# A change to a kernel

A Trainium2 kernel in raw Bass. Each change is traced through the code before it is run; then its result is given, and at the end why.

## The inputs

From the reference program:

~~~python
D_MODEL = 1024
BATCH = 1
SEQ = 1024
DEPTH = 2
DEC_BATCH = 1
DEC_SEQ = 256
PAST_LEN = 128
N_EVEN = (DEPTH + 1) // 2
N_ODD = DEPTH // 2
D_FF = 4 * D_MODEL
EPS = 1e-6
GDN_HEADS = 4
GDN_DK = 128
GDN_DV = 128
GDN_CONV = 5
GDN_CHUNK = 64
GDN_W = GDN_HEADS * GDN_DV
GDN_COLS = 4 * GDN_W + 4 * GDN_HEADS
RWKV_HEADS = 8
RWKV_N = 64
RWKV_W = RWKV_HEADS * RWKV_N
RWKV_DECAY_LORA = 64
RWKV_AAA_LORA = 64
RWKV_GATE_LORA = 128
RWKV_LN_EPS = 64e-5
RWKV_COLS = 3 * RWKV_W + 2 * RWKV_DECAY_LORA + 2 * RWKV_AAA_LORA + RWKV_GATE_LORA
P_EVEN = GDN_COLS + RWKV_COLS
MLA_HEADS = 8
MLA_Q_LORA = 256
MLA_KV_LORA = 128
MLA_NOPE = 128
MLA_ROPE = 64
MLA_V = 128
ROPE_BASE = 10000.0
Q_BLOCK = 128
P_ODD = MLA_Q_LORA + MLA_KV_LORA + MLA_ROPE
kernel_name = 'hybrid_gdn_rwkv7_mla_encoder'
~~~

The reference program's inputs, by name, type and shape:

~~~text
x_prompt: float32 [1, 1024, 1024]
x_sample: float32 [1, 256, 1024]
norm_mix_pre: float32 [2, 1024]
norm_mix_post: float32 [2, 1024]
norm_ffn_pre: float32 [2, 1024]
norm_ffn_post: float32 [2, 1024]
w_ff1: float32 [2, 1024, 4096]
w_ff2: float32 [2, 4096, 1024]
w_in_even: float32 [1, 1024, 3984]
w_out_even: float32 [1, 1024, 1024]
gdn_conv: float32 [1, 5, 1536]
gdn_A_log: float32 [1, 2, 4]
gdn_dt_bias: float32 [1, 2, 4]
gdn_o_norm: float32 [1, 128]
rwkv_mu: float32 [1, 2, 1920]
rwkv_w0: float32 [1, 2, 512]
rwkv_w2: float32 [1, 2, 64, 512]
rwkv_a0: float32 [1, 2, 512]
rwkv_a2: float32 [1, 2, 64, 512]
rwkv_g2: float32 [1, 128, 512]
rwkv_k_k: float32 [1, 512]
rwkv_k_a: float32 [1, 512]
rwkv_r_k: float32 [1, 8, 64]
rwkv_ln_g: float32 [1, 512]
rwkv_ln_b: float32 [1, 512]
w_in_odd: float32 [1, 1024, 448]
mla_q_norm: float32 [1, 256]
mla_w_q_b: float32 [1, 256, 1536]
mla_kv_norm: float32 [1, 128]
mla_w_kv_b: float32 [1, 128, 2048]
w_out_odd: float32 [1, 1024, 1024]
~~~

## The kernel

This version passes the check below. Parts that the changes do not touch are left out, as marked.

~~~python
import math
from contextlib import ExitStack
import numpy as np
import concourse.bass as bass
from concourse import mybir
F32 = mybir.dt.float32
F32R = mybir.dt.float32r
ACT = mybir.ActivationFunctionType
ALU = mybir.AluOpType
AX = mybir.AxisListType
P = 128
D = 1024
KB = D // P
T_PROMPT, T_SAMPLE = 1024, 256
NT = T_PROMPT + T_SAMPLE
TILES = NT // P
# ... lines 17 to 19 left out
GH, GD = 4, 128
GW = GH * GD
RH, RN = 8, 64
RW = RH * RN
RB = RW // P
LN_EPS = 64e-5
GDN_COLS = 4 * GW + 4 * GH
CONV_BLOCKS = 3 * GW // P
RWKV_BLOCKS = 15
# ... lines 29 to 41 left out
class Chain:
    def __init__(self, eng, sem, i=None, per=0, before=0):
        self.eng, self.sem, self.i, self.per, self.before, self.n = eng, sem, i, per, before, 0
    def __call__(self, ins):
        self.n += 1
        ins.then_inc(self.sem, 1)
        self.eng.wait_ge(self.sem, self.n if self.i is None else self.i * self.per + (self.before + self.n))
    def done(self):
        assert self.i is None or self.n == self.per, (self.sem, self.n, self.per)
class Env:
    def __init__(self, nc, stack, tag):
        self.nc, self.stack, self.tag, self.made = nc, stack, tag, []
    def sb(self, name, shape, dtype=F32):
        return self.stack.enter_context(self.nc.sbuf_tensor(f"{self.tag}_{name}", shape, dtype))
    def pair(self, name, shape):
        return [self.sb(f"{name}_{part}", shape, F32R) for part in ("high", "low")]
    def banks(self, n):
        return [self.stack.enter_context(self.nc.psum_tensor(f"{self.tag}_bank{i}", [P, 512], F32)) for i in range(n)]
    def sem(self, name):
        sem = self.sems.enter_context(self.nc.semaphore(f"{self.tag}_{name}"))
        self.made.append(sem)
        return sem
# ... lines 64 to 71 left out
def residual_norm(nc, E, x_src, x_dst, hT, ident, X, g_post, g_pre):
# ... lines 73 to 84 left out
    (gains, eps_set, mix_squares, mix_root, mix_chain, mix_scaled, x_updated, x_squares, x_root, x_chain, h_ready, turned,
     scaled, high_done, low_done, stored, loaded, tick) = (E.sem(n) for n in names)
    n_gains = 16 * (mixed + (g_pre is not None))
    TURNS, TURNS_P = TILES // 2, TILES_P // 2
    with nc.Block() as block:
        @block.sync
        def _(sp):
            def pair_of(view, i):
                return view[:, bass.ds(2 * i, 2), :]
            if mixed:
                sp.dma_start(x_old[:, :, :], pair_of(x_src[0], 0)).then_inc(loaded, 16)
                sp.dma_start(gpost[:, :], g_post.partition_broadcast(P)).then_inc(gains, 16)
# ... lines 97 to 99 left out
            if mixed:
                with sp.Fori(0, TURNS_P - 1) as i:
                    sp.wait_ge(x_updated, 2 * i + 2)
                    sp.dma_start(x_old[:, :, :], pair_of(x_src[0], i + 1)).then_inc(loaded, 16)
                    sp.dma_start(pair_of(x_dst[0], i), pair_of(X, i)).then_inc(stored, 16)
                sp.wait_ge(x_updated, 2 * TURNS_P)
                sp.dma_start(x_old[:, :, :], x_src[1]).then_inc(loaded, 16)
                sp.dma_start(pair_of(x_dst[0], TURNS_P - 1), pair_of(X, TURNS_P - 1)).then_inc(stored, 16)
                sp.wait_ge(x_updated, TILES)
                sp.dma_start(x_dst[1], pair_of(X, TURNS_P)).then_inc(stored, 16)
                sp.wait_ge(stored, 16 * TURNS)
            else:
                sp.dma_start(pair_of(X, 0), pair_of(x_src[0], 0)).then_inc(loaded, 16)
                with sp.Fori(0, TURNS_P - 1) as i:
                    sp.wait_ge(loaded, 16 * i + 16)
                    sp.dma_start(pair_of(X, i + 1), pair_of(x_src[0], i + 1)).then_inc(loaded, 16)
                sp.wait_ge(loaded, 16 * TURNS_P)
                sp.dma_start(pair_of(X, TURNS_P), x_src[1]).then_inc(loaded, 16)
# ... lines 118 to 132 left out
        def _(act):
# ... lines 134 to 143 left out
            def begin(i):
                for j in range(2):
                    if mixed:
                        act.wait_ge(x_updated, 2 * i + j + 1)
                    elif j == 0:
                        act.wait_ge(loaded, 16 * i + 16)
# ... lines 150 to 165 left out
        def _(pool):
            def mixer(i):
                pool.wait_ge(loaded, 16 * i + 16)
                for j in range(2):
# ... lines 170 to 172 left out
                    pool.tensor_tensor(x, x, x_old[:, j:j + 1, :], ALU.add).then_inc(x_updated, 1)
# ... lines 174 to 182 left out
        def _(dve):
# ... lines 184 to 198 left out
            def finish(i):
                for j in range(2):
                    dve.wait_ge(turned, 2 * i + j + 1)
# ... lines 202 to 210 left out
        def _(pe):
            def finish(i):
                for j in range(2):
# ... lines 214 to 216 left out
                    last.then_inc(turned, 1)
            if g_pre is not None:
                in_turns(pe, lambda i: None, lambda i: None, finish)
def in_proj_fm(nc, E, hT, w_in, first_col, turns, dst, weights, conv):
# ... lines 221 to 227 left out
    bank = E.banks(8)
    BANK = (0, 1, 2, 3, 4, 5, 6, 7, 2)
    w_loaded = [E.sem(f"w_loaded{j}") for j in range(3)]
    stored = [E.sem(f"stored{j}") for j in range(3)]
    w_high, w_low, multiplied, copied, taps_done, silu_done, dve_chain, zeroed, taps_loaded, setup_chain = (
        E.sem(n) for n in ("w_high", "w_low", "multiplied", "copied", "taps_done", "silu_done", "dve_chain", "zeroed",
# ... lines 234 to 238 left out
    with nc.Block() as block:
        @block.sync
        def _(sp):
# ... lines 242 to 246 left out
            def store(i, j):
                sp.wait_ge(silu_done if conv else taps_done, 3 * i + j + 1 + (0 if conv else CREDIT))
                blk = dst[bass.ds(i * 3 + j, 1)].rearrange("b p n -> p b n")
                sp.dma_start(blk[:, :, 0:T_PROMPT], mixed[j][:, 0:T_PROMPT].unsqueeze(1)).then_inc(stored[j], 16)
                sp.dma_start(blk[:, :, T_PROMPT:NT], mixed[j][:, T_PROMPT + PAD:SPAN].unsqueeze(1)).then_inc(stored[j], 16)
# ... lines 252 to 260 left out
            for j in range(3):
                sp.wait_ge(stored[j], 32 * (turns + 1))
# ... lines 263 to 309 left out
        def _(dve):
            dve.sem_inc(taps_done, CREDIT)
            for j in range(3):
                dve.memset(padded[j][:, :], 0.0).then_inc(zeroed, 1)
                dve.sem_inc(stored[j], 32)
# ... lines 315 to 322 left out
            with dve.Fori(0, turns) as i:
                link = Chain(dve, dve_chain, i, 3 * (n_taps - 1))
                for j in range(3):
                    dve.wait_ge(copied, 9 * i + 3 * j + 3 + CREDIT)
                    dve.wait_ge(stored[j], 32 * i + 32)
                    b = i * 3 + j
                    out = mixed[j][:, :].unsqueeze(1)
                    for u in range(n_taps):
# ... lines 331 to 336 left out
                        else:
                            dve.scalar_tensor_tensor(out, src, c, out, ALU.mult, ALU.add).then_inc(taps_done, 1)
                link.done()
def in_proj_tm(nc, E, hT, w_in, gates, z_dst):
# ... lines 341 to 344 left out
    bank = E.banks(8)
    w_loaded, w_high, w_low, multiplied, silu_done, ab_done = (
        E.sem(n) for n in ("w_loaded", "w_high", "w_low", "multiplied", "silu_done", "ab_done"))
    stored = [E.sem(f"stored{j}") for j in range(2)]
    with nc.Block() as block:
        @block.sync
        def _(sp):
            sp.dma_start(w_raw[:, :, :], w_in.rearrange("(k p) n -> p k n", p=P)[:, :, 3 * GW:GDN_COLS]).then_inc(w_loaded, 16)
            for t in range(TILES):
                sp.wait_ge(silu_done, t + 1)
                sp.dma_start(z_dst[t], z[t % 2][:, :]).then_inc(stored[t % 2], 16)
            for j in range(2):
                sp.wait_ge(stored[j], 16 * (TILES // 2))
        @block.tensor
        def _(pe):
            for t in range(TILES):
# ... lines 361 to 363 left out
                for half, (c0, n) in enumerate(((0, GW), (GW, n_ab))):
                    for k in range(KB):
                        if t + half == 0:
                            pe.wait_ge(w_low, k + 1)
                        last = product(pe, bank[2 * (t % 4) + half][:, 0:n], both(hT, slice(None), k, slice(t * P, (t + 1) * P)),
                                       both(w, slice(None), k, slice(c0, c0 + n)), k == 0, k == KB - 1)
                last.then_inc(multiplied, 1)
        @block.scalar
        def _(act):
# ... lines 373 to 375 left out
            for t in range(TILES):
                act.wait_ge(multiplied, t + 1)
                if t >= 2:
                    act.wait_ge(stored[t % 2], 16 * (t // 2))
# ... lines 380 to 389 left out
def feed_forward(nc, E, hT, acc, w1, w2):
# ... lines 391 to 396 left out
    w2_sb = E.pair("w2", [P, GB, D])
# ... lines 398 to 400 left out
    bank = E.banks(8)
    w1_loaded, w2_loaded, w1_high, w1_low, w2_high, w2_low, up_product, relu_done, squared, f_high, f_low, down_product, added, zeroed = (
        E.sem(n) for n in ("w1_loaded", "w2_loaded", "w1_high", "w1_low", "w2_high", "w2_low", "up_product", "relu_done",
                           "squared", "f_high", "f_low", "down_product", "added", "zeroed"))
    w1v = w1.rearrange("(k p) n -> p k n", p=P)
    w2v = w2.rearrange("(b p) n -> p b n", p=P)
# ... lines 407 to 409 left out
    with nc.Block() as block:
# ... lines 411 to 420 left out
        def _(pe):
            with pe.Fori(0, GROUPS) as i:
                pe.wait_ge(w1_low, i + 1)
                for u, (q, b) in enumerate(UNITS):
                    t0, n = PIECES[q]
                    pe.wait_ge(relu_done, UP * i + u + 1)
                    for k in range(KB):
                        last = product(pe, bank[u % 4][:, 0:n], both(w1_sb, slice(None), k, slice(b * P, (b + 1) * P)),
                                       both(hT, slice(None), k, slice(t0, t0 + n)), k == 0, k == KB - 1)
                    last.then_inc(up_product, 1)
                pe.wait_ge(w2_low, i + 1)
                for t in range(TILES):
                    if t % 4 == 0:
                        pe.wait_ge(f_low, UP * i + GB * (t // 4 + 1) + 2)
                    for half in range(2):
                        u = 2 * t + half
                        pe.wait_ge(added, DOWN * i + u + 1)
                        for b in range(GB):
                            last = product(pe, bank[4 + u % 4][:, :], both(f, slice(None), b, slice(t * P, (t + 1) * P)),
                                           both(w2_sb, slice(None), b, slice(half * 512, (half + 1) * 512)),
# ... lines 441 to 486 left out
        def _(dve):
# ... lines 488 to 492 left out
            with dve.Fori(0, GROUPS) as i:
                def low(u):
# ... lines 495 to 499 left out
                for u, (q, b) in enumerate(UNITS):
# ... lines 501 to 505 left out
                    if u > 0:
                        low(u - 1)
                low(UP - 1)
                for u in range(DOWN):
                    dve.wait_ge(down_product, DOWN * i + u + 1)
                    a = acc[:, u // 2, (u % 2) * 512:(u % 2 + 1) * 512]
                    dve.tensor_tensor(a, a, bank[4 + u % 4][:, :], ALU.add).then_inc(added, 1)
                dve.wait_ge(added, DOWN * i + DOWN + 4)
def prepare_tokens(nc, E, ins, ident, eps, gates, rates, conv_fm, shift_fm, fm_both, fm_dir, tm_both, tm_dir):
    def two(name, shape):
        return [E.sb(f"{name}_{j}", shape) for j in range(2)]
    qkv = two("qkv", [P, CONV_BLOCKS, P])
    rk = two("rk", [P, RWKV_BLOCKS, P])
    squares = two("squares", [P, 3 * GH, P])
    root = two("root", [NORMS, P])
    fb = two("fb", [P, 3, GH, P])
    fd = [two(f"fd{d}", [P, 2, RB, P]) for d in range(2)]
    tb = two("tb", [P, 5, GW])
    td = [two(f"td{d}", [P, RW]) for d in range(2)]
    a = [two(f"a{d}", [P, RB, P]) for d in range(2)]
    kk_raw, k_a_part, k_rest, r_weighed, rksum = (
        two(n, [P, RB, P]) for n in ("kk_raw", "k_a_part", "k_rest", "r_weighed", "rksum"))
    th, sg = two("th", [P, P]), two("sg", [P, P])
# ... lines 529 to 535 stand in the diff
    excl = [E.sb(f"excl{d}", [P, P]) for d in range(2)]
    a_log, dt = E.sb("a_log", [P, 2 * GH]), E.sb("dt", [P, 2 * GH])
    ra, rb, rc = (E.sb(n, [P, TILES, 2 * GH]) for n in ("ra", "rb", "rc"))
    bank = E.banks(8)
# ... lines 540 to 552 stand in the diff
        return ap.rearrange("p (b n) -> p b n", n=P)
    def fm_vec(v):
        return v.rearrange("(b p) -> p b", p=P)
    def by_tile(ap):
        return ap.rearrange("p (t h) -> p t h", h=GH)
# ... lines 558 to 612 stand in the diff
                    pe.wait_ge(s["normal"], 3 * (n - 2) + 3)
                for k in range(GH):
                    pe.transpose(bank[V_BANK[0]][:, k * P:(k + 1) * P], qkv[j][:, 2 * GH + k, :], ident[:, :])
                for k in range(RB):
                    last = pe.transpose(bank[V_BANK[1]][:, k * P:(k + 1) * P], rk[j][:, 2 * RB + k, :], ident[:, :])
                last.then_inc(s["turned"], 1)
            def a_product(n):
# ... lines 620 to 622 left out
                for d in range(2):
                    for k in range(RB):
                        last = pe.matmul(bank[A_BANK[d]][:, k * P:(k + 1) * P], a2[64 * d:64 * d + 64, k * P:(k + 1) * P],
                                         rk[j][64 * d:64 * d + 64, 13, :], start=True, stop=True)
                last.then_inc(s["a_product"], 1)
            def sums(n):
                pe.wait_ge(s["squared"], 2 * n + 2)
                if n >= 1:
                    pe.wait_ge(s["normal"], 3 * n)
                for b in range(3 * GH):
                    last = pe.matmul(bank[SUMS][0:NORMS, 0:P], norm_cols[:, b, :], squares[n % 2][:, b, :],
                                     start=(b == 0), stop=(b == 3 * GH - 1))
                last.then_inc(s["sums"], 1)
            def gate(n):
                pe.wait_ge(s["low"], 2 * n + 2)
                if n >= 1:
                    pe.wait_ge(s["k_out"], n)
# ... lines 640 to 651 stand in the diff
                for b in (*range(GH, 2 * GH), *range(GH), *range(2 * GH, 3 * GH)):
                    last = pe.matmul(bank[SPREAD[b // GH]][:, (b % GH) * P:(b % GH + 1) * P], norm_rows[:, b, :],
                                     root[n % 2][:, :], start=True, stop=True)
                    if b % GH == GH - 1:
# ... lines 656 to 662 stand in the diff
            def k_turn(n):
                pe.wait_ge(s["normal"], 3 * n + 1)
                pe.wait_ge(s["gate_out"], n + 1)
                for k in range(GH):
                    last = pe.transpose(bank[K_BANK][:, k * P:(k + 1) * P], fb[n % 2][:, 0, k, :], ident[:, :])
                last.then_inc(s["k_turned"], 1)
            pe.wait_ge(s["rate_params"], 16 * 6)
            pe.wait_ge(s["params"], PARAMS)
            for d in range(2):
                pe.wait_ge(s["to_act"], 2 + d)
                g = rates["g"][d][:, :, :].rearrange("p t h -> p (t h)")
                for u, of in enumerate((incl[d], excl[1 - d], ones)):
                    pe.matmul(bank[W_BANK[d]][:, u * P:u * P + N_TH], of[:, :], g, start=True, stop=True).then_inc(s["rate_summed"], 1)
            turn(0)
            a_product(0)
            for n in range(TILES):
                sums(n)
                if n + 1 < TILES:
                    turn(n + 1)
                    a_product(n + 1)
                gate(n)
                if n == 0:
                    pe.wait_ge(s["rate_act_chain"], 11)
                w(n)
                spread(n)
                bonus(n)
                k_turn(n)
        @block.scalar
# ... lines 691 to 697 stand in the diff
                act.activation(th[j][:, :], rk[j][:, 12, :], ACT.Tanh).then_inc(s["low"], 1)
                act.wait_ge(s["from_k"], 4 * n + 1)
                act.activation(squares[j][:, 2 * GH:3 * GH, :], kk_raw[j][:, :, :], ACT.Square).then_inc(s["squared"], 1)
            def v_out(n):
# ... lines 702 to 708 stand in the diff
                j = n % 2
                act.activation(sg[j][:, :], rk[j][:, 14, :], ACT.Sigmoid).then_inc(s["low"], 1)
                act.wait_ge(s["a_product"], n + 1)
                if n >= 2:
                    act.wait_ge(s["bonus_in"], n - 1)
                    act.wait_ge(s["b_out"], 2 * (n - 1))
                for d in range(2):
                    for k in range(RB):
                        last = act.activation(a[d][j][:, k, :], bank[A_BANK[d]][:, k * P:(k + 1) * P], ACT.Sigmoid,
# ... lines 718 to 726 left out
            act.activation(rb[:, :, :], rb[:, :, :], ACT.Ln, bias=ones[:, 0:1]).then_inc(s["to_dve"], 1)
            act.wait_ge(s["to_act"], 3)
            link(act.activation(rc[:, :, :], gates[:, :, 2 * GH:4 * GH], ACT.Exp, scale=-1.0))
            act.activation(rc[:, :, :], rc[:, :, :], ACT.Identity, bias=ones[:, 0:1]).then_inc(s["to_dve"], 1)
            for d in range(2):
                act.wait_ge(s["rate_summed"], 3 * d + 3)
                for u, name in enumerate(("exp_G", "exp_rest", "exp_last")):
                    act.activation(rates[name][d][:, :, :], by_tile(bank[W_BANK[d]][:, u * P:u * P + N_TH]),
                                   ACT.Exp).then_inc(s["rate_act_chain"], 1)
                act.activation(rates["G"][d][:, :, :], by_tile(bank[W_BANK[d]][:, 0:N_TH]), ACT.Copy).then_inc(s["rate_act_chain"], 1)
            squares_qk(0)
            v_out(0)
            sigmoids(0)
            for n in range(TILES):
                j = n % 2
                more = n + 1 < TILES
                act.wait_ge(s["sums"], n + 1)
                act.activation(root[j][:, :], bank[SUMS][0:NORMS, 0:P], ACT.Sqrt, bias=eps[0:NORMS, :]).then_inc(s["rooted"], 1)
# ... lines 745 to 765 stand in the diff
                r, k = rk[j][:, 0:RB, :], rk[j][:, RB:2 * RB, :]
                for dst, src, weight in ((kk_raw, k, k_k), (k_a_part, k, k_a), (k_rest, k, one_ka), (r_weighed, r, r_k)):
                    pool.tensor_tensor(dst[j][:, :, :], src, bc(weight[:, :], P), ALU.mult).then_inc(s["from_k"], 1)
            pool.wait_ge(s["params"], PARAMS)
            pool.wait_ge(s["setup"], 2)
            from_k(0)
            for n in range(TILES):
                j = n % 2
                if n + 1 < TILES:
                    from_k(n + 1)
# ... lines 776 to 782 stand in the diff
        def _(dve):
            dve.memset(eps[:, :], EPS).then_inc(s["setup"], 1)
            dve.wait_ge(s["params"], PARAMS)
            dve.tensor_scalar(one_ka[:, :], k_a[:, :], -1.0, 1.0, ALU.mult, ALU.add).then_inc(s["setup"], 1)
            dve.wait_ge(s["rate_params"], 16 * 6)
            link = Chain(dve, s["rate_chain"])
            link(dve.tensor_tensor(rc[:, :, :], gates[:, :, 0:2 * GH], bcm(dt[:, :], TILES), ALU.add))
# ... lines 790 to 793 left out
            link(dve.tensor_tensor(ra[:, :, :], ra[:, :, :], rb[:, :, :], ALU.add))
# ... lines 795 to 798 left out
            link(dve.reciprocal(rc[:, :, :], rc[:, :, :]))
            for d in range(2):
                link(dve.tensor_copy(rates["beta"][d][:, :, :], rc[:, :, d * GH:(d + 1) * GH]))
                link(dve.tensor_scalar(rates["neg_beta"][d][:, :, :], rc[:, :, d * GH:(d + 1) * GH], -1.0, None, ALU.mult))
            link = Chain(dve, s["dve_chain"])
            for n in range(TILES):
# ... lines 805 to 813 stand in the diff
                    link(dve.tensor_tensor(k_dir, a[d][j][:, :, :], k_a_part[j][:, :, :], ALU.mult))
                    dve.tensor_tensor(k_dir, k_dir, k_rest[j][:, :, :], ALU.add).then_inc(s["k_dir"], 1)
                dve.wait_ge(s["k_dir"], 2 * n + 2)
                if n >= 2:
                    dve.wait_ge(s["bonus_product"], n - 1)
# ... lines 819 to 824 stand in the diff
                dve.scalar_tensor_tensor(fb[j][:, 1, :, :], qkv[j][:, 0:GH, :], GD ** -0.5, blocks(bank[SPREAD[0]][:, :]),
                                         ALU.mult, ALU.mult).then_inc(s["normal"], 1)
                dve.wait_ge(s["spread"], 3 * n + 3)
# ... lines 828 to 833 stand in the diff
                                  ALU.mult).then_inc(s["bonus_out"], 1)
def mix_scopes(nc, phase, dram, ins, acc, gates, ident, conv_fm, shift_fm, z_tm, stop):
    fm_both = dram("fm_both", [TILES, P, 3 * GW])
    fm_dir = [dram(f"fm_dir{d}", [TILES, P, 2 * RW]) for d in range(2)]
    tm_both = dram("tm_both", [TILES, P, 5 * GW])
    tm_dir = [dram(f"tm_dir{d}", [TILES, P, RW]) for d in range(2)]
    with ExitStack() as own:
        def sb(name, shape):
            return own.enter_context(nc.sbuf_tensor(name, shape, F32))
# ... lines 843 to 845 left out
        phase("prepare", prepare_tokens, ins, ident, eps, gates, rates, conv_fm, shift_fm, fm_both, fm_dir, tm_both, tm_dir)
        if stop > 2:
            phase("scan", recurrences, ins, ident, rates, shift_fm, fm_both, fm_dir, tm_both, tm_dir, acc)
        if stop > 3:
            phase("gate", gate_and_project, ins, ident, acc, z_tm, tm_both, ins["w_out_even"][0])
def recurrences(nc, E, ins, ident, rates, shift_fm, fm_both, fm_dir, tm_both, tm_dir, out):
# ... lines 852 to 871 left out
    fb = [E.sb(f"fb{d}", [P, 3, GH, P]) for d in range(2)]
    rr = [E.sb(f"r{d}", [P, RB, P]) for d in range(2)]
    fd = [E.sb(f"fd{d}", [P, 2, RB, P]) for d in range(2)]
    tb = [E.sb(f"tb{d}", [P, 3, GW]) for d in range(2)]
    td = [E.sb(f"td{d}", [P, RW]) for d in range(2)]
    AR = [E.sb(f"AR{d}", [P, RB, 2, P]) for d in range(2)]
    BK = [E.sb(f"BK{d}", [P, 2, RW]) for d in range(2)]
# ... lines 879 to 887 left out
    BT, KT = [f[:, 0, :, :] for f in fd], [f[:, 1, :, :] for f in fd]
# ... lines 889 to 892 left out
    inc_cols = [slice(1, EDGES), slice(0, P)]
    exc_cols = [slice(0, P), slice(1, EDGES)]
# ... lines 895 to 901 left out
    ones = E.sb("ones", [P, P])
# ... lines 903 to 908 left out
    names = ("consts", "cleared", "g_rows", "g_sums", "g_shift", "g_decay", "gram", "gram_used", "w_sums", "w_exp",
             "b_rows", "k_rows", "ar_ready", "turned", "turned_out", "b_pairs", "b_pairs_used", "k_pairs", "k_pairs_used",
# ... lines 911 to 916 left out
    s = {n: E.sem(n) for n in names}
    ar_in = [E.sem(f"ar_in{d}") for d in range(2)]
    dir_in = [E.sem(f"dir_in{d}") for d in range(2)]
    gdn_in = [E.sem(f"gdn_in{d}") for d in range(2)]
    v_in = [E.sem(f"v_in{d}") for d in range(2)]
# ... lines 922 to 962 left out
    with nc.Block() as block:
        @block.sync
        def _(sp):
# ... lines 966 to 970 left out
            sp.dma_start(ones[:, :], ins["c_ones"]).then_inc(s["consts"], 16)
            sp.dma_start(head_cols[:, :], ins["c_head_cols"]).then_inc(s["consts"], 16)
            def load_ar(d, i, o):
                t = tile(d, i, o)
                sp.dma_start(rr[d][:, :, :], shift_fm.rearrange("b p n -> p b n")[:, 0:RB, bass.ds(t * P, P)]).then_inc(ar_in[d], 16)
                sp.dma_start(fb[d][:, 2, :, :].rearrange("p b n -> p (b n)").unsqueeze(1),
                             fm_both[bass.ds(t, 1)].rearrange("o p n -> p o n")[:, :, 2 * GW:3 * GW]).then_inc(ar_in[d], 16)
            def load_dir(d, i, o):
                t = tile(d, i, o)
                sp.dma_start(td[d][:, :].unsqueeze(1), tm_dir[d][bass.ds(t, 1)].rearrange("o p n -> p o n")).then_inc(dir_in[d], 16)
                sp.dma_start(fd[d][:, :, :, :].rearrange("p a b n -> p (a b n)").unsqueeze(1),
                             fm_dir[d][bass.ds(t, 1)].rearrange("o p n -> p o n")).then_inc(dir_in[d], 16)
            def load_gdn(d, i, o):
                t = tile(d, i, o)
                sp.dma_start(tb[d][:, 0:2, :].rearrange("p a n -> p (a n)").unsqueeze(1),
                             tm_both[bass.ds(t, 1)].rearrange("o p n -> p o n")[:, :, 0:2 * GW]).then_inc(gdn_in[d], 16)
                sp.dma_start(fb[d][:, 0:2, :, :].rearrange("p a b n -> p (a b n)").unsqueeze(1),
                             fm_both[bass.ds(t, 1)].rearrange("o p n -> p o n")[:, :, 0:2 * GW]).then_inc(gdn_in[d], 16)
            def load_v(d, i, o):
                t = tile(d, i, o)
                sp.dma_start(tb[d][:, 2, :].unsqueeze(1),
                             tm_both[bass.ds(t, 1)].rearrange("o p n -> p o n")[:, :, 2 * GW:3 * GW]).then_inc(v_in[d], 16)
# ... lines 993 to 1009 left out
        def _(pe):
            pe.wait_ge(s["consts"], CONSTS)
            pe.wait_ge(s["cleared"], 9)
            def g_sums(i, o, d):
                pe.wait_ge(s["g_rows"], nth(2, i, o, d + 1))
                pe.matmul(ps[:, 4 + d, :], ones[:, :], grow[:, :, :], start=True, stop=True).then_inc(s["g_sums"], 1)
# ... lines 1016 to 1055 left out
            def turn(i, n, d, src):
                if n > 0:
                    pe.wait_ge(s["turned_out"], 4 * i + n)
                for k in range(RB):
                    last = pe.transpose(ps[:, 0, k * P:(k + 1) * P], src[d][:, k, :], ident[:, :])
                last.then_inc(s["turned"], 1)
# ... lines 1062 to 1176 left out
            def one_turn(i, more):
# ... lines 1178 to 1201 left out
                pe.wait_ge(s["turned_out"], 4 * i + 4)
# ... lines 1203 to 1286 left out
        def _(act):
# ... lines 1288 to 1316 left out
            def turned(i, n, d, part):
                act.wait_ge(s["turned"], 4 * i + n + 1)
                act.activation(BK[d][:, part, :], ps[:, 0, :], ACT.Copy).then_inc(s["turned_out"], 1)
# ... lines 1320 to 1402 left out
        def _(pool):
# ... lines 1404 to 1417 left out
            def first_inverse_of(i, o, q, per, merged, masked, made):
                pool.tensor_tensor(NTc[q][:, :, :], NTc[q][:, :, :], backward_part[q][:, :, :], ALU.add).then_inc(s[merged], 1)
# ... lines 1420 to 1423 left out
                pool.tensor_tensor(first_inverse[q], first_inverse[q], bcm(ident[:, :], GR), ALU.add).then_inc(s[made], 1)
# ... lines 1425 to 1481 left out
        def _(dve):
            dve.wait_ge(s["consts"], CONSTS)
            dve.wait_ge(s["cleared"], 9)
            def shift(link, i, o, d):
# ... lines 1486 to 1488 left out
                dve.tensor_tensor(decay[d][:, :, :], decay[d][:, :, :], bcm(outside[d][:, :], GH),
                                  ALU.add).then_inc(s["g_shift"], 1)
# ... lines 1491 to 1500 left out
            def gx(i, o, v):
                m = v + 1
                if m < LAST:
                    dve.wait_ge(s["gz_product"], nth(LAST - 1, i, o, m))
                    x = x_halves(0, m)
                    dve.tensor_tensor(x, x, in_halves(heads(ps[:, 2, :]), m), ALU.add).then_inc(s["gx_joined"], 1)
                dve.wait_ge(s["gzt_product"], nth(LAST, i, o, m))
                x = xt_halves(0, m)
                dve.tensor_tensor(x, x, in_halves(heads(ps[:, 3, :]), m), ALU.add).then_inc(s["gxt_joined"], 1)
# ... lines 1510 to 1650 left out
def gate_and_project(nc, E, ins, ident, mix, z_tm, tm_both, w_out):
# ... lines 1652 to 1666 left out
    params, eps_set, centred, squared, summed, rooted, inverse, dve_chain, act_chain, pool_chain, used_g, used_r = (
        E.sem(n) for n in ("params", "eps_set", "centred", "squared", "summed", "rooted", "inverse", "dve_chain",
                           "act_chain", "pool_chain", "used_g", "used_r"))
    w_high, w_low_dve, w_low_pool, turned, high_done, low_done, multiplied, done = (
        E.sem(n) for n in ("w_high", "w_low_dve", "w_low_pool", "turned", "high_done", "low_done", "multiplied", "done"))
    loaded = [E.sem(f"loaded{j}") for j in range(2)]
# ... lines 1673 to 1679 left out
    with nc.Block() as block:
        @block.sync
        def _(sp):
            def load(t):
                j = t % 2
                sp.dma_start(z[j][:, :], z_tm[t]).then_inc(loaded[j], 16)
                sp.dma_start(gb[j][:, :, :].rearrange("p a n -> p (a n)"), tm_both[t][:, 3 * GW:5 * GW]).then_inc(loaded[j], 16)
# ... lines 1687 to 1783 left out
        def _(dve):
# ... lines 1785 to 1798 left out
            def normalize(t):
                j, orr, of = t % 2, heads_r(t), mix[:, t, GW:D]
# ... lines 1801 to 1809 left out
            def low(t):
# ... lines 1811 to 1834 left out
def project_out(nc, E, ident, mix, w_out):
# ... lines 1836 to 1842 left out
    w_high, w_low, turned, high_done, low_done, multiplied, done = (
        E.sem(n) for n in ("w_high", "w_low", "turned", "high_done", "low_done", "multiplied", "done"))
    def halves(ap):
        return ap[:, :, :].rearrange("p (a b) n -> p a (b n)", a=2)
    with nc.Block() as block:
# ... lines 1848 to 1893 left out
        def _(dve):
            def low(t):
# ... lines 1896 to 1904 left out
def latents(nc, E, ins, hT, spare, qlT, kvlT, krT):
# ... lines 1906 to 1909 left out
    ones = E.sb("ones", [P, P])
# ... lines 1911 to 1917 left out
    bank = E.banks(8)
    w_loaded, w_high, w_low = (E.sem(n) for n in ("w_loaded", "w_high", "w_low"))
    loaded, eps_set, multiplied, raw_out, squared, sums, rooted, normal, rope_done, dve_chain = (
        E.sem(n) for n in ("loaded", "eps_set", "multiplied", "raw_out", "squared", "sums", "rooted", "normal", "rope_done",
                           "dve_chain"))
    w_in = ins["w_in_odd"][0].rearrange("(k p) n -> p k n", p=P)
# ... lines 1924 to 1997 left out
def values(nc, E, ins, kvlT, V):
    w = E.sb("w", [P, MH * MV])
    bank = E.banks(8)
    loaded, product, act_out, dve_out = (E.sem(n) for n in ("loaded", "product", "act_out", "dve_out"))
# ... lines 2002 to 2028 left out
def attend(nc, E, ins, ident, qlT, kvlT, krT, V, out):
# ... lines 2030 to 2052 left out
    with nc.Block() as block:
        @block.sync
        def _(sp):
            def load(h):
                c = h * (NOPE + ROPE)
                sp.dma_start(wq[:, :, :], w_q[:, :, bass.ds(c, NOPE)]).then_inc(s["w_loaded"], 16)
                sp.dma_start(wr[:, :, 0, :], w_q[:, :, bass.ds(c + NOPE, ROPE)]).then_inc(s["w_loaded"], 16)
                sp.dma_start(wr[:, :, 1, 0:half], w_q[:, :, bass.ds(c + NOPE + half, half)]).then_inc(s["w_loaded"], 16)
                sp.dma_start(wr[:, :, 1, half:ROPE], w_q[:, :, bass.ds(c + NOPE, half)]).then_inc(s["w_loaded"], 16)
                sp.dma_start(wk[:, :], w_kv[:, bass.ds(h * (NOPE + MV), NOPE)]).then_inc(s["w_loaded"], 16)
# ... lines 2063 to 2204 left out
def latent_tensors(nc, stack):
    return [stack.enter_context(nc.sbuf_tensor(name, shape, F32))
# ... lines 2207 to 2213 left out
def program(nc, ins, outs, stop=99):
# ... lines 2215 to 2218 left out
    with ExitStack() as whole:
# ... lines 2220 to 2235 left out
        conv_fm = dram("conv", [CONV_BLOCKS, P, NT])
        shift_fm = dram("shift", [RWKV_BLOCKS, P, NT])
# ... lines 2238 to 2248 left out
        def pair(stack, name):
            return [stack.enter_context(nc.sbuf_tensor(f"{name}_{part}", [P, KB, NT], F32R)) for part in ("high", "low")]
        with ExitStack() as wide:
            hT = pair(wide, "hT_first")
            phase("norm0", residual_norm, x_in, None, hT, ident, acc, None, ins["norm_mix_pre"][0])
            w_in = ins["w_in_even"][0]
# ... lines 2255 to 2285 left out
def constants():
# ... lines 2287 to 2291 left out
    of = np.where(block < 2 * GH, block, 2 * GH + 2 * (block - 2 * GH) + s[:, :, None] // RN)
# ... lines 2293 to 2323 left out
    arrays, ins = {}, {}
# ... lines 2325 to 2327 left out
        ins[name] = nc.dram_tensor(f"in_{name}", a.shape, F32, kind="ExternalInput").ap()
# ... lines 2329 to 2332 left out
~~~

## The check

Each version is built for the chip and then run in the instruction-level simulator with its race detector on. The run must end, and the outputs must be finite and agree with the reference within bounds. A version can fail by a data race, a semaphore race, a deadlock, NaN or inf, wrong values, a read of memory that it has not written, or a refusal by the build. The simulator fills memory that was never written with NaN and refuses most reads of bytes that still belong to an earlier tile.

## Change 1, to the kernel above

~~~diff
--- before.py
+++ after.py
@@ -529,7 +529,7 @@
     ones, head_cols = E.sb("ones", [P, P]), E.sb("head_cols", [P, 2])
     norm_cols, norm_rows = E.sb("norm_cols", [P, 3 * GH, NORMS]), E.sb("norm_rows", [NORMS, 3 * GH, P])
     w2, a2, g2 = (E.sb(n, [P, RW]) for n in ("w2", "a2", "g2"))
-    w0 = E.sb("w0", [1, 2 * RW])
+    w0 = E.sb("w0", [P, 2 * RW])
     a0 = [E.sb(f"a_bias{d}", [P, RB]) for d in range(2)]
     k_k, k_a, r_k, one_ka = (E.sb(n, [P, RB]) for n in ("k_k", "k_a", "r_k", "one_ka"))
     incl = [E.sb(f"incl{d}", [P, P]) for d in range(2)]
@@ -540,13 +540,13 @@
     V_BANK, A_BANK, SUMS, W_BANK, GATE = (0, 1), (2, 3), 4, (5, 6), 7
     SPREAD, K_BANK, BONUS = (0, 1, 4), 7, 6
     names = ("params", "setup", "turned", "a_product", "from_k", "squared", "low", "turned_out", "a_out", "sums", "rooted",
-             "inverse", "spread", "gate_product", "gate_out", "normal", "b_out", "k_dir", "bonus_in", "w_product", "w_out",
+             "inverse", "spread", "gate_product", "gate_out", "normal", "b_out", "k_dir", "bonus_in", "w_product", "w_in", "w_out",
              "k_turned", "k_out", "bonus_product", "bonus_out", "dve_chain",
              "rate_params", "rate_chain", "rate_act_chain", "to_act", "to_dve", "rate_summed")
     s = {n: E.sem(n) for n in names}
-    loaded = [E.sem(f"loaded{j}") for j in range(2)]
-    stored = [E.sem(f"stored{j}") for j in range(2)]
-    STORES = 16 * 6
+    rk_loaded, qkv_loaded, v_stored, fb_stored, gb_stored, k_stored, td_stored, fd_stored = (
+        [E.sem(f"{n}{j}") for j in range(2)] for n in ("rk_loaded", "qkv_loaded", "v_stored", "fb_stored", "gb_stored",
+                                                       "k_stored", "td_stored", "fd_stored"))
     PARAMS = 16 * 13
     N_TH = TILES * GH
     def blocks(ap):
@@ -558,55 +558,73 @@
     with nc.Block() as block:
         @block.sync
         def _(sp):
-            def load(n):
-                j, cols = n % 2, slice(n * P, (n + 1) * P)
-                sp.dma_start(rk[j][:, :, :], shift_fm.rearrange("b p n -> p b n")[:, :, cols]).then_inc(loaded[j], 16)
-                sp.dma_start(qkv[j][:, :, :], conv_fm.rearrange("b p n -> p b n")[:, :, cols]).then_inc(loaded[j], 16)
+            def load_rk(n):
+                cols = slice(n * P, (n + 1) * P)
+                sp.dma_start(rk[n % 2][:, :, :], shift_fm.rearrange("b p n -> p b n")[:, :, cols]).then_inc(rk_loaded[n % 2], 16)
+            def load_qkv(n):
+                cols = slice(n * P, (n + 1) * P)
+                sp.dma_start(qkv[n % 2][:, :, :], conv_fm.rearrange("b p n -> p b n")[:, :, cols]).then_inc(qkv_loaded[n % 2], 16)
+            def reload_rk(n):
+                if n + 2 < TILES:
+                    sp.wait_ge(s["from_k"], 4 * n + 4)
+                    sp.wait_ge(s["low"], 2 * n + 2)
+                    sp.wait_ge(s["turned"], n + 1)
+                    sp.wait_ge(s["a_product"], n + 1)
+                    load_rk(n + 2)
+            def store_v(n):
+                sp.wait_ge(s["turned_out"], 2 * n + 2)
+                sp.dma_start(tm_both[n][:, GW:3 * GW], tb[n % 2][:, 1:3, :].rearrange("p a n -> p (a n)")).then_inc(v_stored[n % 2], 16)
+            load_rk(0)
             sp.dma_start(a_log[:, :], ins["gdn_A_log"].rearrange("n d h -> (n d h)").partition_broadcast(P)).then_inc(s["rate_params"], 16)
             sp.dma_start(dt[:, :], ins["gdn_dt_bias"].rearrange("n d h -> (n d h)").partition_broadcast(P)).then_inc(s["rate_params"], 16)
+            load_qkv(0)
             for dst, src in ((a0[0], ins["rwkv_a0"][0][0]), (a0[1], ins["rwkv_a0"][0][1]), (k_k, ins["rwkv_k_k"][0]), (k_a, ins["rwkv_k_a"][0]),
                              (r_k, ins["rwkv_r_k"][0].rearrange("h n -> (h n)"))):
                 sp.dma_start(dst[:, :], fm_vec(src), allow_slow_non_contiguous=True).then_inc(s["params"], 16)
-            load(0)
             for dst, src in ((ones, ins["c_ones"]), (head_cols, ins["c_head_cols"]),
                              (w2, ins["rwkv_w2"][0].rearrange("d l c -> (d l) c")),
                              (a2, ins["rwkv_a2"][0].rearrange("d l c -> (d l) c")), (g2, ins["rwkv_g2"][0]),
-                             (w0, ins["rwkv_w0"].rearrange("n d c -> n (d c)"))):
+                             (w0, ins["rwkv_w0"].rearrange("n d c -> n (d c)").partition_broadcast(P))):
                 sp.dma_start(dst[:, :], src).then_inc(s["params"], 16)
             sp.dma_start(norm_cols[:, :, :], ins["c_norm_cols"]).then_inc(s["params"], 16)
             sp.dma_start(norm_rows[:, :, :], ins["c_norm_rows"]).then_inc(s["params"], 16)
             for d in range(2):
                 sp.dma_start(incl[d][:, :], ins["c_incl"][d]).then_inc(s["rate_params"], 16)
                 sp.dma_start(excl[d][:, :], ins["c_excl"][d]).then_inc(s["rate_params"], 16)
-            load(1)
+            load_rk(1)
+            load_qkv(1)
+            reload_rk(0)
+            store_v(0)
             for n in range(TILES):
                 j = n % 2
-                if n + 2 < TILES:
-                    sp.wait_ge(s["from_k"], 4 * n + 4)
-                    sp.wait_ge(s["low"], 2 * n + 2)
-                    sp.wait_ge(s["normal"], 3 * n + 3)
-                    load(n + 2)
-                sp.wait_ge(s["k_dir"], 2 * n + 2)
-                sp.wait_ge(s["normal"], 3 * n + 3)
-                sp.dma_start(fm_both[n], fb[j][:, :, :, :].rearrange("p a b n -> p (a b n)")).then_inc(stored[j], 16)
                 for d in range(2):
                     sp.wait_ge(s["w_out"], 2 * n + d + 1)
-                    sp.dma_start(tm_dir[d][n], td[d][j][:, :]).then_inc(stored[j], 16)
-                for d in range(2):
-                    sp.wait_ge(s["b_out"], 2 * n + d + 1)
-                    sp.dma_start(fm_dir[d][n], fd[d][j][:, :, :, :].rearrange("p a b n -> p (a b n)")).then_inc(stored[j], 16)
-                sp.wait_ge(s["turned_out"], 2 * n + 2)
+                    sp.dma_start(tm_dir[d][n], td[d][j][:, :]).then_inc(td_stored[j], 16)
+                sp.wait_ge(s["normal"], 3 * n + 3)
+                if n + 2 < TILES:
+                    load_qkv(n + 2)
+                sp.dma_start(fm_both[n], fb[j][:, :, :, :].rearrange("p a b n -> p (a b n)")).then_inc(fb_stored[j], 16)
+                if n + 1 < TILES:
+                    reload_rk(n + 1)
+                    store_v(n + 1)
                 sp.wait_ge(s["gate_out"], n + 1)
                 sp.wait_ge(s["bonus_out"], n + 1)
+                sp.dma_start(tm_both[n][:, 3 * GW:5 * GW], tb[j][:, 3:5, :].rearrange("p a n -> p (a n)")).then_inc(gb_stored[j], 16)
                 sp.wait_ge(s["k_out"], n + 1)
-                sp.dma_start(tm_both[n], tb[j][:, :, :].rearrange("p a n -> p (a n)")).then_inc(stored[j], 16)
+                sp.dma_start(tm_both[n][:, 0:GW], tb[j][:, 0, :]).then_inc(k_stored[j], 16)
+                for d in range(2):
+                    sp.wait_ge(s["k_dir"], 2 * n + d + 1)
+                    sp.wait_ge(s["b_out"], 2 * n + d + 1)
+                    sp.dma_start(fm_dir[d][n], fd[d][j][:, :, :, :].rearrange("p a b n -> p (a b n)")).then_inc(fd_stored[j], 16)
             for j in range(2):
-                sp.wait_ge(stored[j], STORES * (TILES // 2))
+                for of, per_tile in ((v_stored, 16), (fb_stored, 16), (gb_stored, 16), (k_stored, 16), (td_stored, 32), (fd_stored, 32)):
+                    sp.wait_ge(of[j], per_tile * (TILES // 2))
         @block.tensor
         def _(pe):
             def turn(n):
                 j = n % 2
-                pe.wait_ge(loaded[j], 32 * (n // 2) + 32)
+                pe.wait_ge(qkv_loaded[j], 16 * (n // 2) + 16)
+                pe.wait_ge(rk_loaded[j], 16 * (n // 2) + 16)
                 if n == 1:
                     pe.wait_ge(s["turned_out"], 2)
                 elif n >= 2:
@@ -640,12 +658,10 @@
                 pe.matmul(bank[GATE][:, :], sg[n % 2][:, :], g2[:, :], start=True, stop=True).then_inc(s["gate_product"], 1)
             def w(n):
                 if n >= 1:
-                    pe.wait_ge(s["w_out"], 2 * n)
                     pe.wait_ge(s["bonus_out"], n)
                 for d in range(2):
-                    pe.matmul(bank[W_BANK[d]][:, :], th[n % 2][64 * d:64 * d + 64, :], w2[64 * d:64 * d + 64, :], start=True, stop=False)
-                    pe.matmul(bank[W_BANK[d]][:, :], ones[0:1, :], w0[0:1, d * RW:(d + 1) * RW], start=False, stop=True
-                              ).then_inc(s["w_product"], 1)
+                    pe.matmul(bank[W_BANK[d]][:, :], th[n % 2][64 * d:64 * d + 64, :], w2[64 * d:64 * d + 64, :], start=True,
+                              stop=True).then_inc(s["w_product"], 1)
             def spread(n):
                 pe.wait_ge(s["inverse"], n + 1)
                 pe.wait_ge(s["turned_out"], 2 * min(n + 2, TILES))
@@ -656,7 +672,7 @@
                         last.then_inc(s["spread"], 1)
             def bonus(n):
                 pe.wait_ge(s["bonus_in"], n + 1)
-                pe.wait_ge(s["w_out"], 2 * n + 2)
+                pe.wait_ge(s["w_in"], 2 * n + 2)
                 for k in range(RB):
                     last = pe.matmul(bank[BONUS][:, 2 * k:2 * k + 2], rksum[n % 2][:, k, :], head_cols[:, :], start=True, stop=True)
                 last.then_inc(s["bonus_product"], 1)
@@ -691,7 +707,8 @@
         def _(act):
             def squares_qk(n):
                 j = n % 2
-                act.wait_ge(loaded[j], 32 * (n // 2) + 32)
+                act.wait_ge(qkv_loaded[j], 16 * (n // 2) + 16)
+                act.wait_ge(rk_loaded[j], 16 * (n // 2) + 16)
                 if n >= 2:
                     act.wait_ge(s["sums"], n - 1)
                 act.activation(squares[j][:, 0:2 * GH, :], qkv[j][:, 0:2 * GH, :], ACT.Square).then_inc(s["squared"], 1)
@@ -702,7 +719,8 @@
                 j = n % 2
                 act.wait_ge(s["turned"], n + 1)
                 if n >= 2:
-                    act.wait_ge(stored[j], STORES * (n // 2))
+                    act.wait_ge(v_stored[j], 16 * (n // 2))
+                    act.wait_ge(s["bonus_out"], n - 1)
                 for u in range(2):
                     act.activation(tb[j][:, 1 + u, :], bank[V_BANK[u]][:, :], ACT.Copy).then_inc(s["turned_out"], 1)
             def sigmoids(n):
@@ -745,21 +763,25 @@
                 if more:
                     v_out(n + 1)
                 act.wait_ge(s["gate_product"], n + 1)
+                if n >= 2:
+                    act.wait_ge(gb_stored[j], 16 * (n // 2))
                 act.activation(tb[j][:, 3, :], bank[GATE][:, :], ACT.Copy).then_inc(s["gate_out"], 1)
                 if more:
                     squares_qk(n + 1)
                 for d in range(2):
-                    act.wait_ge(s["w_product"], 2 * n + d + 1)
-                    act.activation(td[d][j][:, :], bank[W_BANK[d]][:, :], ACT.Sigmoid).then_inc(s["w_out"], 1)
+                    act.wait_ge(s["w_in"], 2 * n + d + 1)
+                    act.activation(td[d][j][:, :], td[d][j][:, :], ACT.Sigmoid).then_inc(s["w_out"], 1)
                 if more:
                     sigmoids(n + 1)
                 act.wait_ge(s["k_turned"], n + 1)
+                if n >= 2:
+                    act.wait_ge(k_stored[j], 16 * (n // 2))
                 act.activation(tb[j][:, 0, :], bank[K_BANK][:, :], ACT.Copy).then_inc(s["k_out"], 1)
         @block.gpsimd
         def _(pool):
             def from_k(n):
                 j = n % 2
-                pool.wait_ge(loaded[j], 32 * (n // 2) + 32)
+                pool.wait_ge(rk_loaded[j], 16 * (n // 2) + 16)
                 if n >= 2:
                     pool.wait_ge(s["normal"], 3 * (n - 2) + 3)
                     pool.wait_ge(s["bonus_in"], n - 1)
@@ -776,7 +798,7 @@
                 pool.wait_ge(s["normal"], 3 * n + 3)
                 pool.wait_ge(s["a_out"], 2 * n + 2)
                 if n >= 2:
-                    pool.wait_ge(stored[j], STORES * (n // 2))
+                    pool.wait_ge(fd_stored[j], 32 * (n // 2))
                 for d in range(2):
                     pool.tensor_tensor(fd[d][j][:, 0, :, :], fb[j][:, 2, :, :], a[d][j][:, :, :], ALU.mult).then_inc(s["b_out"], 1)
         @block.vector
@@ -805,9 +827,14 @@
                 j = n % 2
                 dve.wait_ge(s["rooted"], n + 1)
                 dve.reciprocal(root[j][:, :], root[j][:, :]).then_inc(s["inverse"], 1)
+                if n >= 2:
+                    dve.wait_ge(td_stored[j], 32 * (n // 2))
+                for d in range(2):
+                    dve.wait_ge(s["w_product"], 2 * n + d + 1)
+                    dve.tensor_tensor(td[d][j][:, :], bank[W_BANK[d]][:, :], w0[:, d * RW:(d + 1) * RW], ALU.add).then_inc(s["w_in"], 1)
                 dve.wait_ge(s["from_k"], 4 * n + 4)
                 if n >= 2:
-                    dve.wait_ge(stored[j], STORES * (n // 2))
+                    dve.wait_ge(fd_stored[j], 32 * (n // 2))
                 for d in range(2):
                     dve.wait_ge(s["a_out"], 2 * n + d + 1)
                     k_dir = fd[d][j][:, 1, :, :]
@@ -819,6 +846,8 @@
                 link(dve.tensor_tensor(rksum[j][:, :, :], fd[0][j][:, 1, :, :], fd[1][j][:, 1, :, :], ALU.add))
                 dve.tensor_tensor(rksum[j][:, :, :], rksum[j][:, :, :], r_weighed[j][:, :, :], ALU.mult).then_inc(s["bonus_in"], 1)
                 dve.wait_ge(s["spread"], 3 * n + 1)
+                if n >= 2:
+                    dve.wait_ge(fb_stored[j], 16 * (n // 2))
                 dve.tensor_tensor(fb[j][:, 0, :, :], qkv[j][:, GH:2 * GH, :], blocks(bank[SPREAD[1]][:, :]),
                                   ALU.mult).then_inc(s["normal"], 1)
                 dve.wait_ge(s["spread"], 3 * n + 2)
@@ -828,6 +857,8 @@
                 dve.tensor_tensor(fb[j][:, 2, :, :], kk_raw[j][:, :, :], blocks(bank[SPREAD[2]][:, :]),
                                   ALU.mult).then_inc(s["normal"], 1)
                 dve.wait_ge(s["bonus_product"], n + 1)
+                if n >= 2:
+                    dve.wait_ge(gb_stored[j], 16 * (n // 2))
                 dve.wait_ge(s["turned_out"], 2 * n + 2)
                 dve.tensor_tensor(tb[j][:, 4, :].rearrange("p (h n) -> p h n", h=RH),
                                   tb[j][:, 2, :].rearrange("p (h n) -> p h n", h=RH), bc(bank[BONUS][:, 0:RH], RN),
~~~

### Trace

1. Hunks in order.
- `w0` goes from `[1, 2 * RW]` to `[P, 2 * RW]`.
- The semaphore set gains `w_in`. `loaded`/`stored` become eight pairs, and `STORES` goes.
- The SP queue is rewritten: separate `rk`/`qkv` loads, early `reload_rk` and `store_v`, split `tm_both` stores, and a `w0` load with `partition_broadcast(P)`.
- PE: `turn` waits are renamed, `w` loses the bias matmul and the `w_out` wait, and `bonus` waits on `w_in`.
- ACT: `squares_qk`, `v_out`, the gate copy, the `td` sigmoid (now in place) and the k copy get new waits.
- Pool: `rk_loaded` and `fd_stored` replace the old waits.
- DVE: adds `w0` to banks 5 and 6 into `td`, and waits on `td_stored`, `fd_stored`, `fb_stored` and `gb_stored`.

2. Space and semaphores. A `[1, N]` tensor already reserves its bytes on every partition, so `w0` stays at 4096 bytes. The names in `s` number 33, and sixteen paired semaphores make 49 for this phase.

3. Does the `w0` load fit its destination? `rearrange("n d c -> n (d c)")` gives [1, 1024]. The printed uses of `partition_broadcast(P)` act on 1-D sources (`"n d h -> (n d h)"`, `g_post`) and yield two dims. On a 2-D source a prepended dim would give [128, 1, 1024] against `dst[:, :]` of [128, 1024]. Elements and their order agree (1024 values per partition, step 0 over partitions), so the data would be right. Whether the builder insists on equal rank is not settled by the printed lines, and the Trainium skill does not say. This stays an open risk. The count is 5 + 6 + 2 = 13 params, so `PARAMS` holds. DVE waits on it before its loop, hence before reading `w0`.

4. Is the new DVE add legal and ordered? It has one PSUM input, one SBUF input and an fp32 SBUF output, which is allowed. Tile 0: PE `w(0)` gives `w_product` 1 and 2, DVE waits 1 then 2, writes `td[d][0]` and gives `w_in` 1 and 2. ACT waits the same values, applies the sigmoid in place and gives `w_out`. SP waits `w_out` 1 and 2, then stores. Tile 2: DVE waits `td_stored[0]` >= 32, which is both tile 0 stores. Tile 2's stores follow `w_out` 5 and 6, which follow that wait, so no later increment can fill the count. Values are the same sum, and the lone matmul has start and stop both set.

5. PE dropped `s["w_out"]` in `w(n)`. Who protects banks 5 and 6? The reader is now DVE. `bonus(n-1)` waits `w_in` >= 2n earlier on PE, and `w(n)` waits `bonus_out` >= n for the bonus read of bank 6. In `bonus(n)`, `w_in` >= 2n+2 shows both adds have completed before bank 6 is written. The rate reads by ACT are covered by `rate_act_chain` 11 before `w(0)`.

6. `th[j]` is rewritten by `squares_qk(n+2)`. ACT waited `w_in` 2n+2 in tile n, which DVE gives only after `w_product` 2n+2, so PE has read it. `sg` is covered by `gate_product`.

7. `rk` reload. Readers of tile n are PE `turn` (`turned` n+1), PE `a_product` (n+1), ACT block 12 and block 14 (`low` 2n+2) and Pool (`from_k` 4n+4). `reload_rk` waits on all four. No printed DVE line reads `rk`. Those same values also prove that the old `rk_loaded[j]` waiters have passed.

8. `qkv` reload after `normal` 3n+3. DVE reads q and k for that count. The V transposes precede `spread(n)` on PE. ACT's squares lead to `sums`, `rooted`, `inverse` and `spread`. All readers are finished.

9. `tb` slots. For tile n >= 2, `v_out` waits `v_stored[j]` 16*(n//2) and `bonus_out` n-1. The second covers DVE's read of `tb[j][:, 2, :]` in tile n-2, which `v_stored` alone would not. Slot 3 waits `gb_stored` on ACT, slot 4 waits it on DVE, and slot 0 waits `k_stored`. The stores take columns 0:GW, GW:3GW and 3GW:5GW of `tm_both[n]`, which are disjoint and complete.

10. Does `fb_stored` protect every reader of `fb`? It misses `k_turn(n-2)` on PE and Pool's `b_out` read. DVE waited `fd_stored[j]` 32*(n//2) earlier in the tile. SP issued those stores only after `k_out` n-1, and the second of them only after `b_out` 2(n-2)+2. `k_out` follows `k_turned`, so both reads ended before the first `fb` write.

11. `fd`: DVE writes part 1 and Pool part 0, each after `fd_stored`. SP waits both `k_dir` and `b_out` before each store. `rksum` reads on DVE precede the next writes through its own later waits. The dropped `k_dir` wait before the `fb` store protects nothing in `fb`.

12. Deadlock, first trip. Before its loop SP waits `from_k` 4, `low` 2, `turned` 1, `a_product` 1 and `turned_out` 2. All six rate DMAs, thirteen params and both tiles' loads are already issued, so PE reaches `turn(0)` and `a_product(0)`. In tile 0 PE needs tile 1's loads, which are issued. SP passes `w_out` 2, `normal` 3, then `low` 4: `sigmoids(1)` comes after the tile 0 `w_in` waits on ACT, which are reachable.

13. Middle trip, n = 4. ACT `v_out(5)` waits `v_stored[1]` 32 (tile 3's store, issued in trip 2) and `bonus_out` 4 (tile 3). PE `turn(5)` needs `rk(5)`, issued by `reload_rk(3)` in trip 2, and `qkv(5)`, from trip 3. DVE needs `td_stored[0]` 64, from trip 2, and then `w_product` 9, where PE `w(4)` itself waits for `bonus_out` 4, and `gate(4)` before it for `low` 10 and `k_out` 4. SP in trip 4 waits on tile 5's `low` 12 and `turned_out` 12 before storing tile 4's gate part. Neither needs a tile 4 store, so no cycle forms. The wait lines of `a_product` are left out, but they are unchanged.

14. Last trip, n = 9. The guards stop `load_qkv`, `reload_rk` and `store_v`. `rk(9)` came from `reload_rk(7)` and `qkv(9)` from trip 7. Each parity has five stores: 16*5 and 32*5 match the final waits.

15. Weighing. No race, semaphore fault or cycle was found. The riskiest new access is DVE's rewrite of `fb[j][:, 0, :, :]` against PE's `k_turn`. It is closed by `sp.wait_ge(s["k_out"], n + 1)` ahead of the `fd` stores that DVE waits for. What remains is the rank of the broadcast `w0` source, which would be a refusal by the build if ranks must match. The forecast is a pass, with that doubt kept.

Verdict before the run: it passes the check (chance of passing: 69 in 100).

### Result

The version passed the check.

## Why change 1 passed

A near version failed with a data race:

~~~text
RaceCondition: Single-core race (core 0)
WRITE(prepare_tb_0) without proper synchronization with prior op READ(prepare_tb_0) which is DVE instruction #192, but this WRITE is only synchronized with DVE instructions through #191.
Prior Instruction I-3894 : DVE TensorTensor wait:S[prepare_turned_out]>=2 out=[dt.float32@prepare_tb_0_set+2048:[[2560, 128], [1, 512]]] in=[dt.float32@prepare_tb_0_set+1024:[[2560, 128], [1, 512]], dt.float32@prepare_bank6_set:[[512, 128], [1, 8], [0, 64]]] op=AluOpType.mult  update:S[prepare_bonus_out]++1
[cut]
~~~

From that version to this one:

~~~diff
--- before.py
+++ after.py
@@ -721,4 +721,5 @@
                 if n >= 2:
                     act.wait_ge(v_stored[j], 16 * (n // 2))
+                    act.wait_ge(s["bonus_out"], n - 1)
                 for u in range(2):
                     act.activation(tb[j][:, 1 + u, :], bank[V_BANK[u]][:, :], ACT.Copy).then_inc(s["turned_out"], 1)
~~~

The easiest break was in the `tb` slots. Before the change, `v_out` waited for `stored[j]`, whose count included a whole `tm_both[n]` store issued after `sp.wait_ge(s["bonus_out"], n + 1)`, so it also covered DVE's read of `tb[j][:, 2, :]`. Now `store_v(n)` waits only for `turned_out`, so `v_stored[j]` can be full while DVE has yet to read V for the bonus. In tile 1, ACT calls `v_out(2)` and rewrites `tb[0]` slots 1 and 2. `act.wait_ge(s["bonus_out"], n - 1)` then requires 1, which is tile 0's bonus.

The near version lacks only that line. Its message names the unfinished read: I-3894 on DVE reads `prepare_tb_0` from offset 1024 (slot 2), multiplies by bank 6, writes offset 2048 (slot 4) and increments `prepare_bonus_out`. The unordered WRITE is not named in full; it is likely the Copy in `v_out`. The rule comes from the code and the message: a rewrite must be ordered after every reader, and a store's semaphore covers another engine's read only if the store was issued after a wait that covers that read.

On a chip. No chip run of this version is shown, and a pass in the simulator leaves that open.

The trace in hindsight. The forecast was right. Step 9 decided it: it names `bonus_out` n-1 as covering DVE's read "which `v_stored` alone would not", which is what the near run shows. The open doubt in step 3, whether a broadcast of a 2-D `w0` source fits `dst[:, :]`, is settled: the build accepted it and the values agreed. Step 15 ranked `k_turn` against the `fb` rewrite as the riskiest access; the near run shows a fault at the `tb` access instead, while a version without the `fb` protection was not run. Step 13 leaned on the left-out wait lines of `a_product` being unchanged, and step 7 on printed DVE lines only. The pass bears both out in the simulator.

To carry over. When one store semaphore is split so that part of a buffer is stored earlier, list every other engine that reads that part, and check that the next writer waits for each reader as well as for the store.
